# A change to a kernel

A Trainium2 kernel in Tile for eight cores. Each change is traced through the code before it is run; then its result is given, and at the end why.

## The inputs

From the reference program:

~~~python
D_MODEL = 1024
BATCH = 1
SEQ = 512
DEPTH = 1
CHUNK = 64
HEAD_DIM = 64
SWA_Q_HEADS = 8
SWA_KV_HEADS = 2
SWA_WINDOW = 128
SWA_WIN_CHUNKS = SWA_WINDOW // CHUNK
FOX_HEADS = 8
FOX_BLOCK = 128
MEM_LEN = 256
MEM_HEADS = 4
MEM_HEAD_DIM = D_MODEL // MEM_HEADS
D_FF = 2816
N_BRANCH = 2
ROPE_THETA = 10000.0
LN_EPS = 1e-5
NEG_INF = -1e30
ALPHA = (2.0 * DEPTH) ** 0.25
BETA = (8.0 * DEPTH) ** -0.25
SWA_Q = SWA_Q_HEADS * HEAD_DIM
SWA_KV = SWA_KV_HEADS * HEAD_DIM
FOX_W = FOX_HEADS * HEAD_DIM
IN_SIZES = (SWA_Q, SWA_KV, SWA_KV, FOX_W, FOX_W, FOX_W, FOX_HEADS, N_BRANCH * D_MODEL)
kernel_name = "hybrid_swa_sink_fox_macaron_deepnorm_layer"
~~~

The reference program's inputs, by name, type and shape, before any split over the cores:

~~~text
x: bfloat16 [1, 512, 1024]
mem: bfloat16 [1, 256, 1024]
ffn1_w_gate: bfloat16 [1, 1024, 2816]
ffn1_w_up: bfloat16 [1, 1024, 2816]
ffn1_w_down: bfloat16 [1, 2816, 1024]
ln1_g: bfloat16 [1, 1024]
ln1_b: bfloat16 [1, 1024]
mix_w_in: bfloat16 [1, 1024, 4360]
mix_b_gate: bfloat16 [1, 2, 1024]
mix_b_forget: bfloat16 [1, 8]
swa_sinks: bfloat16 [1, 8]
mix_w_branch_swa: bfloat16 [1, 512, 1024]
mix_w_branch_fox: bfloat16 [1, 512, 1024]
mix_w_out: bfloat16 [1, 1024, 1024]
ln2_g: bfloat16 [1, 1024]
ln2_b: bfloat16 [1, 1024]
mem_w_q: bfloat16 [1, 1024, 1024]
mem_w_k: bfloat16 [1, 1024, 1024]
mem_w_v: bfloat16 [1, 1024, 1024]
mem_w_o: bfloat16 [1, 1024, 1024]
ln3_g: bfloat16 [1, 1024]
ln3_b: bfloat16 [1, 1024]
ffn2_w_gate: bfloat16 [1, 1024, 2816]
ffn2_w_up: bfloat16 [1, 1024, 2816]
ffn2_w_down: bfloat16 [1, 2816, 1024]
ln4_g: bfloat16 [1, 1024]
ln4_b: bfloat16 [1, 1024]
~~~

## The kernel

This version passes the check below. Lines that stand in the diff are not repeated here, as marked.

~~~python
import numpy as np
import ml_dtypes
import concourse.bass as bass
import concourse.tile as tile
from concourse import mybir
BF = mybir.dt.bfloat16
F32 = mybir.dt.float32
ACT = mybir.ActivationFunctionType
ALU = mybir.AluOpType
AX = mybir.AxisListType
GROUP = [list(range(8))]
CORES = ("core_a", "core_b", "hbm")
ALPHA = 2.0 ** 0.25
EPS = 1e-5
NEG = -1e30
SYNC = mybir.DependencyInfo(mybir.DependencyClass.Sync, mybir.DependencyReason.DATA)
LN_SET, EXP_SET, SILU_SET = "natural_log_exp_and_others", "exp_and_others", "silu_and_others"
def input_shard_spec():
    return {
        "ffn1_w_gate": (None, None, CORES),
        "ffn1_w_up": (None, None, CORES),
        "ffn1_w_down": (None, CORES, None),
        "ffn2_w_gate": (None, None, CORES),
        "ffn2_w_up": (None, None, CORES),
        "ffn2_w_down": (None, CORES, None),
        "mem_w_k": (None, None, CORES),
        "mem_w_v": (None, None, CORES),
    }
def _constants():
    bf = ml_dtypes.bfloat16
    pos = np.arange(512, dtype=np.float64)
    inv = 10000.0 ** (-np.arange(32, dtype=np.float64) / 32)
    ang = pos[None, :] * np.tile(inv, 2)[:, None]
    rope = np.tile(np.stack([np.cos(ang), np.sin(ang)], axis=1), (2, 1, 1)).astype(bf)
    ident = np.eye(128)
    rot = np.zeros((128, 128))
    for m in range(128):
        if m % 64 < 32:
            rot[m + 32, m] = -1.0
        else:
            rot[m - 32, m] = 1.0
    causal = np.where(np.arange(128)[None, :] <= np.arange(128)[:, None], 0.0, NEG)
# ... lines 43 to 49 stand in the diff
    return rope, mats, pick.astype(bf)
def kernel(tc, ins, outs):
    nc = tc.nc
    out = outs[0]
    pid = nc.partition_id()
    rope_np, mats_np, pick_np = _constants()
    rope_d = nc.inline_tensor(rope_np, name="rope_table")
    mats_d = nc.inline_tensor(mats_np, name="mats_table")
    pick_d = nc.inline_tensor(pick_np, name="pick_table")
    V, S, T, G = nc.vector, nc.scalar, nc.tensor, nc.gpsimd
    def after(dma, inst):
        tc.add_manual_dep(dma.ins, inst.ins.name, SYNC, reason="keep the DMA queues short")
    E = mybir.EngineType
    with tc.sbuf_pool(name="sb", bufs=1) as sb, tc.psum_pool(name="ps", bufs=1) as ps, \
            tc.manual_schedule(engines={E.PE, E.Activation, E.DVE, E.SP}):
        def bank(name="pb", dt=F32, cols=512):
            return ps.tile([128, cols], dt, tag="pb", bufs=8, name=name)
# ... lines 67 to 77 stand in the diff
            wd = sb.tile([128, 3, 1024], BF, tag="wd", name=f"wd{n}")
            res = []
            for hf in range(2):
                for w, k in ((wg, "gate"), (wu, "up")):
                    res.append(nc.sync.dma_start(out=w[:, 4 * hf:4 * hf + 4, :], in_=ins[f"ffn{n}_w_{k}"][0].rearrange("(k p) f -> p k f", p=128)[:, 4 * hf:4 * hf + 4, :]))
            d = ins[f"ffn{n}_w_down"]
            res.append(nc.sync.dma_start(out=wd[:, 0:2, :], in_=d[0, 0:256, :].rearrange("(k p) f -> p k f", p=128)))
            res.append(nc.sync.dma_start(out=wd[0:96, 2, :], in_=d[0, 256:352, :]))
            return wg, wu, wd, res
# ... lines 87 to 101 stand in the diff
        for j, cols in enumerate(((768 + 64 * pid, 1280 + 64 * pid), (64 * pid, 512 + kvh), (1792 + 64 * pid, 640 + kvh))):
            for b in range(2):
# ... lines 104 to 109 stand in the diff
        nc.sync.dma_start(out=memtok[:], in_=ins["mem"][0].rearrange("(m p) d -> p m d", p=128))
        memw = sb.tile([128, 2, 8, 128], BF, tag="memw", name="memw")
        for i, k in enumerate(("mem_w_k", "mem_w_v")):
            nc.sync.dma_start(out=memw[:, i], in_=ins[k][0].rearrange("(p k) f -> p k f", k=8))
        wgt = sb.tile([128, 8, 256], BF, name="wgt")
        nc.sync.dma_start(out=wgt[:], in_=w_in[:, :, bass.ds(2312 + 256 * pid, 256)])
        memT = sb.tile([128, 8, 256], BF, tag="memT", name="memT")
        wbr = sb.tile([128, 8, 1024], BF, name="wbr")
        nc.sync.dma_start(out=wbr[0:64], in_=ins["mix_w_branch_fox"][0].rearrange("(h p) f -> p h f", p=64))
        warm = sb.tile([128, 512], BF, name="warm")
        V.memset(warm[:], 0.0)
        ones = sb.tile([128, 128], BF, name="ones")
        V.memset(ones[:], 1.0 / 1024)
        one8 = sb.tile([8, 1], F32, name="one8")
        V.memset(one8[:], 1.0)
        eps1 = sb.tile([128, 1], F32, name="eps1")
        V.memset(eps1[:], EPS)
        eps4 = sb.tile([128, 1], F32, name="eps4")
# ... lines 128 to 133 stand in the diff
            p = bank("pw")
            for i in range(n):
                T.matmul(p[:], warm[:, 0:128], warm[:], start=True, stop=True)
        S.preload_act_table_set(SILU_SET)
        spin(7)
        xT = xx[:, 1].rearrange("p a b -> p (a b)").rearrange("p (k t) -> p k t", k=8)
        for t in range(4):
            pk = [bank("xtp", BF), bank("xtp", BF)]
            for k in range(8):
# ... lines 143 to 149 stand in the diff
        def ffn_hidden(xin, wg, wu, n, between=lambda: None):
            h = sb.tile([128, 3, 512], BF, tag="h", name=f"h{n}")
            acc = {}
            def part(f, kk):
                for i, wt in enumerate((wg, wu)):
                    if (f, i) not in acc:
                        acc[f, i] = bank("pgu")
                    for k in kk:
                        T.matmul(acc[f, i][0:FT[f], :], wt[:, k, f * 128:f * 128 + FT[f]], xin(k), start=k == 0, stop=k == 7)
            def glu(f):
                w = FT[f]
                s = sb.tile([128, 512], F32, tag="silu", bufs=2, name="silu")
                S.activation(s[0:w, :], acc[f, 0][0:w, :], ACT.Silu)
                return V.scalar_tensor_tensor(out=h[0:w, f, :], in0=s[0:w, :], scalar=0.5, in1=acc[f, 1][0:w, :], op0=ALU.mult, op1=ALU.mult)
            part(0, range(4))
            part(1, range(4))
            part(0, range(4, 8))
            glu(0)
            part(1, range(4, 8))
            glu(1)
            extra = between()
            part(2, range(8))
# ... lines 172 to 178 stand in the diff
            for i, (a, b) in enumerate(PIECES):
                banks = {}
                stagger = [f for f in range(2)] if i == 0 else []
                for dt in range(a, b) if i == 0 else ():
                    banks[dt] = bank("pd")
                    for f in stagger:
                        T.matmul(banks[dt][:], wd[:, f, dt * 128:(dt + 1) * 128], h[:, f, :], start=f == 0, stop=False)
                for dt in range(a, b):
                    dst = send[i][:, :, (dt - a) * 64:(dt - a + 1) * 64]
                    view = lambda p: p.rearrange("p (s t) -> p s t", t=64)
                    if dt < 7:
                        p = banks[dt] if i == 0 else bank("pd")
                        for f in range(len(stagger), 3):
                            w = FT[f]
                            T.matmul(p[:], wd[0:w, f, dt * 128:(dt + 1) * 128], h[0:w, f, :], start=f == 0, stop=f == 2)
                        if dt % 2:
                            S.copy(dst, view(p[:]))
                        else:
                            V.tensor_copy(dst, view(p[:]))
                    else:
                        for c in range(2):
                            p = bank("pd")
                            for f, w in enumerate(FT):
                                T.matmul(p[:, 0:256], wd[0:w, f, dt * 128:(dt + 1) * 128], h[0:w, f, 256 * c:256 * c + 256], start=f == 0, stop=f == 2)
                            if c:
                                fin = V.tensor_copy(dst[:, 4:8], view(p[:, 0:256]))
                            else:
                                S.copy(dst[:, 0:4], view(p[:, 0:256]))
            with tc.collective(replica_groups=GROUP, shared_outs=[y[:] for y in recv], sems=len(PIECES)) as cc:
                for i in range(len(PIECES)):
# ... lines 209 to 246 stand in the diff
                fin = V.tensor_tensor(out=xo[:, sl], in0=u[:, sl], in1=vrep[:, vi + 1, sl], op=ALU.add)
# ... lines 248 to 261 stand in the diff
                inc = cc.remote_dma_broadcast_einops(xg[:, c].rearrange("p r a t -> p r (a t)"), xo[:, 4 * c:4 * c + 4].rearrange("p a t -> p (a t)"),
                                                     remote_sem=cc.sems[c], repeat="R p f -> S p R f")
                cc.wait_inc(cc.sems[c], inc, acquire=[xg[:, c]])
        def vectors():
            vp = bank("vp", BF)
            T.transpose(vp[:, 0:66], vrow[0:66, :], ident[0:66, 0:66])
            vec = sb.tile([128, 66], F32, name="vec")
            V.tensor_copy(vec[:], vp[:, 0:66])
            bgh = sb.tile([128, 2], F32, name="bgh")
            V.tensor_scalar(out=bgh[:], in0=vec[:, 64:66], scalar1=0.5, scalar2=None, op0=ALU.mult)
            vrep = sb.tile([128, 8, 8, 64], BF, name="vrep")
            for i in range(8):
                G.tensor_copy(vrep[:, i], vec[:, 8 * i:8 * i + 8].unsqueeze(2).to_broadcast([128, 8, 64]))
            sink = sb.tile([128, 1], F32, name="sink")
            V.tensor_copy(sink[:], sinkb[:])
            nsink = sb.tile([128, 1], F32, name="nsink")
            V.tensor_scalar(out=nsink[:], in0=sinkb[:], scalar1=-1.0, scalar2=None, op0=ALU.mult)
            bfor32 = sb.tile([8, 1], F32, name="bfor32")
            V.tensor_copy(bfor32[:], bfor[:])
            return vec, bgh, vrep, sink, nsink, bfor32
        h1, (vec, bgh, vrep, sink, nsink, bfor32) = ffn_hidden(lambda k: xT[:, k, :], wg1, wu1, 1, vectors)
        yrecv, y_last = ffn_down(h1, wd1, 1)
        after(nc.sync.dma_start(out=wbr[64:128], in_=ins["mix_w_branch_swa"][0].rearrange("(h p) f -> p h f", p=64)), y_last)
        for k in range(0, 8, 2):
            p = bank("mtp", BF)
            for kk in range(2):
                for m in range(2):
                    T.transpose(p[:, (2 * kk + m) * 128:(2 * kk + m + 1) * 128], memtok[:, m, bass.ds(k + kk, 128, 8)], ident)
            if k % 4:
# ... lines 291 to 297 stand in the diff
        fz = sb.tile([8, 64], F32, name="fz")
        fa = sb.tile([8, 64], F32, name="fa")
        S.activation(fa[:], pf[0:8, 0:64], ACT.Abs, bias=bfor32[:])
        S.activation(fa[:], fa[:], ACT.Exp, scale=-1.0)
        S.activation(fa[:], fa[:], ACT.Ln, bias=1.0)
        V.tensor_scalar(out=fz[:], in0=pf[0:8, 0:64], scalar1=bfor32[:], scalar2=None, op0=ALU.add)
        fl = sb.tile([8, 64], F32, name="fl")
        V.scalar_tensor_tensor(out=fl[:], in0=fz[:], scalar=0.0, in1=fa[:], op0=ALU.min, op1=ALU.subtract)
        V.tensor_tensor_scan(out=fz[:], data0=one8[:].to_broadcast([8, 64]), data1=fl[:], initial=0.0, op0=ALU.mult, op1=ALU.add)
        fsend = sb.tile([8, 2, 64], BF, name="fsend")
# ... lines 308 to 323 stand in the diff
        with tc.collective(replica_groups=GROUP, shared_outs=[x1g[:], fg[:], kvm[:]], sems=4) as cc:
            gather_halves(cc, x1g, x1)
            inc = cc.remote_dma_broadcast_einops(fg[:].rearrange("p r b t -> p r (b t)"), fsend[:].rearrange("p b t -> p (b t)"), remote_sem=cc.sems[2], repeat="R p f -> S p R f")
            cc.wait_inc(cc.sems[2], inc, acquire=[fg[:]])
            inc = cc.remote_dma_broadcast_einops(kvm[:], kvs[:], remote_sem=cc.sems[3], repeat="R p f -> S p R f")
            cc.wait_inc(cc.sems[3], inc, acquire=[kvm[:]])
        x1r = lambda k: x1g[:, k // 4, :, k % 4, :]
        def project(p, j, hf):
            for k in range(4 * hf, 4 * hf + 4):
                T.matmul(p[:], wmix[:, k, j].rearrange("p a d -> p (a d)"), x1r(k), start=k == 0, stop=k == 7)
        lo, hi = slice(0, 64), slice(64, 128)
        pB = bank("pB")
        project(pB, 1, 0)
        pQ, pK = bank("pQ"), bank("pK")
        def project_fox(kk):
            for k in kk:
                T.matmul(pQ[lo, :], wmix[:, k, 0, 0, :], x1r(k), start=k == 0, stop=k == 7)
                T.matmul(pK[hi, :], wmix[:, k, 0, 1, :], x1r(k), start=k == 0, stop=k == 7)
        project_fox(range(4))
        project(pB, 1, 1)
        tot = sb.tile([8, 8], F32, name="tot")
        V.tensor_tensor(out=tot[:], in0=fg[:, :, 0, 63], in1=fg[:, :, 1, 63], op=ALU.add)
        pre = sb.tile([8, 9], F32, name="pre")
        V.memset(pre[:, 0:1], 0.0)
        V.tensor_tensor_scan(out=pre[:, 1:9], data0=one8[:].to_broadcast([8, 8]), data1=tot[:], initial=0.0, op0=ALU.mult, op1=ALU.add)
        for i in range(2):
            V.tensor_copy(crow[32 * i:32 * i + 8, :].rearrange("p (r t) -> p r t", r=8), fg[:, :, i, :])
        pp = sb.tile([8, 8], BF, name="pp")
        V.tensor_copy(pp[:], pre[:, 0:8])
        V.tensor_copy(crow[64:72, :].rearrange("p (r t) -> p r t", r=8), pp[:].unsqueeze(2).to_broadcast([8, 8, 64]))
        V.tensor_tensor(out=crow[96:104, :].rearrange("p (r t) -> p r t", r=8), in0=pre[:, 0:8].unsqueeze(2).to_broadcast([8, 8, 64]),
                        in1=pp[:].unsqueeze(2).to_broadcast([8, 8, 64]), op=ALU.subtract)
        braw = sb.tile([128, 512], BF, name="braw")
        S.copy(braw[:], pB[:])
        project_fox(range(4, 8))
        pc = bank("pc")
        T.matmul(pc[:], pick[:], crow[:], start=True, stop=True)
        prot = bank("prot")
        T.matmul(prot[:], rotm, braw[:], start=True, stop=True)
        qf = sb.tile([64, 512], BF, name="qf")
        kf = sb.tile([64, 512], BF, name="kf")
        ra = sb.tile([128, 512], F32, tag="silu", bufs=2, name="ra")
        V.tensor_tensor(out=ra[:], in0=pB[:], in1=rope[:, 0, :], op=ALU.mult)
        S.copy(qf[:], pQ[lo, :])
        V.tensor_copy(kf[:], pK[hi, :])
        crep = sb.tile([128, 512], F32, name="crep")
        crep_last = S.copy(crep[:], pc[:])
        rb = sb.tile([128, 512], F32, tag="silu", bufs=2, name="rb")
        V.tensor_tensor(out=rb[:], in0=prot[:], in1=rope[:, 1, :], op=ALU.mult)
        qr = sb.tile([64, 512], BF, name="qr")
        kr = sb.tile([64, 512], BF, name="kr")
        G.tensor_tensor(out=qr[:], in0=ra[lo, :], in1=rb[lo, :], op=ALU.add)
        wout = sb.tile([128, 8, 1024], BF, tag="xx", name="wout")
        src = ins["mix_w_out"][0].rearrange("(k p) f -> p k f", p=128)
        for k in (0, 4):
            after(nc.sync.dma_start(out=wout[:, k:k + 4], in_=src[:, k:k + 4]), crep_last)
# ... lines 380 to 391 stand in the diff
            qi = slice(128 * i, 128 * i + 128)
            if i:
                T.matmul(p[:, 0:128 * i], qf[:, qi], kf[:, 0:128 * i], start=True, stop=True)
            T.matmul(p[:, qi], qf[:, qi], kf[:, qi], start=True, stop=False)
            T.matmul(p[:, qi], ident, causal, start=False, stop=True)
# ... lines 397 to 421 stand in the diff
        s0 = fox_scores(0)
        fox_exp(3, s3)
        V.tensor_tensor(out=kr[:], in0=ra[hi, :], in1=rb[hi, :], op=ALU.add)
        fox_exp(2, s2)
# ... lines 426 to 432 stand in the diff
            n = 128 * (i + 1) - lo_k
            c = 192 * (i % 2)
# ... lines 435 to 499 stand in the diff
        gr = sb.tile([128, 16, 64], BF, tag="memT", name="gr")
        oh = sb.tile([128, 8, 64], BF, name="oh")
        with tc.collective(replica_groups=GROUP, shared_outs=[gr[:], oh[:]], sems=2) as cc:
            inc = cc.remote_dma_broadcast_einops(oh[:], ot[:].rearrange("p (s t) -> p s t", s=8), remote_sem=cc.sems[1], rearrange="R p S f -> S p R f")
            cc.wait_inc(cc.sems[1], inc, acquire=[oh[:]])
            inc = cc.remote_dma_broadcast_einops(gr[:].rearrange("p (r b) t -> p r (b t)", b=2), gsend[:].rearrange("p s b t -> p s (b t)"), remote_sem=cc.sems[0], rearrange="R p S f -> S p R f")
            cc.wait_inc(cc.sems[0], inc, acquire=[gr[:]])
        m1 = sb.tile([128, 8, 64], F32, tag="silu", bufs=2, name="m1")
        m2 = sb.tile([128, 8, 64], F32, tag="silu", bufs=2, name="m2")
        mT = sb.tile([128, 8, 64], BF, name="mT")
        for c in range(2):
            pbs, pbf = bank("pbs"), bank("pbf")
            for dt in range(4):
                for h in range(8):
                    for p, r in ((pbf, lo), (pbs, hi)):
                        T.matmul(p[:, dt * 64:(dt + 1) * 64], wbr[r, h, (4 * c + dt) * 128:(4 * c + dt + 1) * 128], oh[r, h, :], start=h == 0, stop=h == 7)
            sl = slice(4 * c, 4 * c + 4)
            for b, (p, m) in enumerate(((pbs, m1), (pbf, m2))):
                m_last = V.scalar_tensor_tensor(out=m[:, sl], in0=gr[:, 8 * b + 4 * c:8 * b + 4 * c + 4, :], scalar=1.0, in1=p[:, 0:256].rearrange("p (a t) -> p a t", a=4), op0=ALU.add, op1=ALU.mult)
            V.tensor_tensor(out=mT[:, sl], in0=m1[:, sl], in1=m2[:, sl], op=ALU.add)
        after(nc.sync.dma_start(out=wqo[:, 0, 4:8], in_=wq_src[:, 4:8]), m_last)
        for k in (0, 4):
# ... lines 522 to 543 stand in the diff
        V.tensor_scalar(out=qm[:, 4:8].rearrange("p a t -> p (a t)"), in0=pqm[1][:, 0:256], scalar1=1.0 / 16, scalar2=None, op0=ALU.mult)
        mm = sb.tile([128, 2], F32, name="mm")
        ml = sb.tile([128, 2], F32, name="ml")
        pm = sb.tile([128, 2, 256], BF, name="pm")
        pmt = sb.tile([128, 2, 2, 128], BF, name="pmt")
        pom = [bank("pom0"), bank("pom1")]
        om = sb.tile([128, 8, 64], BF, name="om")
        psm = [bank("psm0"), bank("psm1")]
        ptm = [bank("ptm0", BF), bank("ptm1", BF)]
        for a in range(2):
            for i in range(2):
                for hf in range(2):
                    T.matmul(psm[a][64 * hf:64 * hf + 64, 0:256], qm[:, 4 * a + 2 * hf + i, :], kvm[:, 4 * a + 2 * hf + i, 0:256], start=i == 0, stop=i == 1)
            V.tensor_reduce(out=mm[:, a:a + 1], in_=psm[a][:, 0:256], axis=AX.X, op=ALU.max, negate=True)
            S.activation(pm[:, a, :], psm[a][:, 0:256], ACT.Exp, bias=mm[:, a:a + 1], accum_out=ml[:, a:a + 1])
        for a in range(2):
            V.reciprocal(ml[:, a:a + 1], ml[:, a:a + 1])
            V.tensor_scalar(out=pm[:, a, :], in0=pm[:, a, :], scalar1=ml[:, a:a + 1], scalar2=None, op0=ALU.mult)
            for m in range(2):
                T.transpose(ptm[a][:, m * 128:(m + 1) * 128], pm[:, a, 128 * m:128 * m + 128], ident)
            if a:
                S.copy(pmt[:, a].rearrange("p m q -> p (m q)"), ptm[a][:, 0:256])
            else:
                V.tensor_copy(pmt[:, a].rearrange("p m q -> p (m q)"), ptm[a][:, 0:256])
        for a in range(2):
            for h in (2 * a, 2 * a + 1):
                for c in range(2):
                    i = 2 * h + c
                    for m in range(2):
                        T.matmul(pom[a][:, (i % 4) * 64:(i % 4 + 1) * 64], kvm[:, i, 256 + 128 * m:384 + 128 * m],
                                 pmt[:, a, m, 64 * (h % 2):64 * (h % 2) + 64], start=m == 0, stop=m == 1)
            if a:
# ... lines 576 to 582 stand in the diff
        S.preload_act_table_set(SILU_SET)
        spin(6)
        h2, _ = ffn_hidden(lambda k: x3g[:, k // 4, :, k % 4, :], wg2, wu2, 2)
        y2recv, _ = ffn_down(h2, wd2, 2)
        x4t = sb.tile([64, 2, 512], BF, tag="memw", name="x4t")
        def to_tokens(c, x):
            p = bank("px", BF)
            for i in range(4):
                T.transpose(p[0:64, 128 * i:128 * i + 128], x[:, 4 * c + i, :], ident)
            if c:
# ... lines 593 to 599 stand in the diff
            for hf in range(2):
                inc = cc.remote_dma_broadcast_einops(og[hf], x4t[:, hf, :], remote_sem=cc.sems[hf], repeat="R p f -> S p R f")
                cc.wait_inc(cc.sems[hf], inc, acquire=[og[hf]])
        for hf in range(2):
            nc.sync.dma_start(out=out[0].rearrange("(r p) f -> p r f", r=8)[:, :, 512 * hf:512 * hf + 512], in_=og[hf])
~~~

## The check

Each version is built for the chip and then run in the instruction-level simulator with its race detector on. The run must end, and the outputs must be finite and agree with the reference within bounds. A version can fail by a data race, a semaphore race, a deadlock, NaN or inf, wrong values, a read of memory that it has not written, or a refusal by the build. The simulator fills memory that was never written with NaN and refuses most reads of bytes that still belong to an earlier tile. Tile gives a tile its slot at its first write; tiles of one tag take their slots in the order in which the code first writes them, while other ready work may be reordered; a deadlock over slots is found when the kernel is built.

## Change 1, to the kernel above

~~~diff
--- before.py
+++ after.py
@@ -43,7 +43,11 @@
     q, k = np.arange(128)[:, None] // 64, np.arange(192)[None, :] // 64 - 1
     band = np.where((k <= q) & (k >= q - 1), 0.0, NEG)
     first = np.where(band[:, 64:] == 0.0, 0.0, NEG)
-    mats = np.concatenate([ident, rot, causal, band, first], axis=1).astype(bf)
+    res = []
+    for a in (ALPHA, 2 * ALPHA):
+        h = np.float64(bf(a))
+        res += [ident * h, ident * np.float64(bf(a - h))]
+    mats = np.concatenate([ident, rot, causal, band, first] + res, axis=1).astype(bf)
     pick = np.zeros((8, 128, 128))
     for c in range(8):
         pick[c, c::32, :] = -8.0
@@ -67,11 +71,13 @@
         xx = sb.tile([128, 2, 4, 1024], BF, tag="xx", name="xx")
         xtok = xx[:, 0]
         mats = sb.tile([128, mats_np.shape[1]], BF, name="mats")
-        S.dma_start(out=mats[:], in_=mats_d[:, :])
+        S.dma_start(out=mats[:, 0:128], in_=mats_d[:, 0:128])
         for t, e in ((0, nc.sync), (1, nc.sync), (2, S), (3, nc.sync)):
             e.dma_start(out=xtok[:, t, :], in_=ins["x"][0, t * 128:(t + 1) * 128, :])
         ident, rotm, causal = mats[:, 0:128], mats[:, 128:256], mats[:, 256:384]
         band, first = mats[:, 384:576], mats[:, 576:704]
+        alpha1 = [mats[:, 704 + 128 * i:832 + 128 * i] for i in range(2)]
+        alpha2 = [mats[:, 960 + 128 * i:1088 + 128 * i] for i in range(2)]
         def load_ffn(n, gates=None):
             wg = sb.tile([128, 8, 352], BF, tag="wg", name=f"wg{n}")
             wu = sb.tile([128, 8, 352], BF, tag="wu", name=f"wu{n}")
@@ -87,15 +93,7 @@
         wg1, wu1, wd1, _ = load_ffn(1)
         vrow = sb.tile([80, 128], BF, name="vrow")
         NV = ["ln1_g", "ln1_b", "ln2_g", "ln2_b", "ln3_g", "ln3_b", "ln4_g", "ln4_b"]
-        for i, n in enumerate(NV):
-            nc.sync.dma_start(out=vrow[8 * i:8 * i + 8, :], in_=ins[n][0].rearrange("(k p) -> k p", p=128))
         bfor = sb.tile([8, 1], BF, name="bfor")
-        nc.sync.dma_start(out=bfor[:], in_=ins["mix_b_forget"].rearrange("o h -> h o"))
-        nc.sync.dma_start(out=vrow[64:66, :], in_=ins["mix_b_gate"][0].rearrange("n (k p) -> (n k) p", p=128)[bass.ds(pid * 2, 2), :])
-        sinkb = sb.tile([128, 1], BF, name="sinkb")
-        nc.sync.dma_start(out=sinkb[:], in_=ins["swa_sinks"][0:1, bass.ds(pid, 1)].partition_broadcast(128))
-        pick = sb.tile([128, 128], BF, name="pick")
-        nc.sync.dma_start(out=pick[:], in_=pick_d[bass.ds(pid, 1), :, :].rearrange("o h m -> h (o m)"))
         w_in = ins["mix_w_in"][0].rearrange("(k p) f -> p k f", p=128)
         wmix = sb.tile([128, 8, 3, 2, 64], BF, name="wmix")
         kvh = (pid >> 2) * 64
@@ -104,6 +102,12 @@
                 nc.sync.dma_start(out=wmix[:, :, j, b, :], in_=w_in[:, :, bass.ds(cols[b], 64)])
         wfor = sb.tile([128, 8, 8], BF, name="wfor")
         nc.sync.dma_start(out=wfor[:], in_=w_in[:, :, 2304:2312])
+        nc.sync.dma_start(out=vrow[64:66, :], in_=ins["mix_b_gate"][0].rearrange("n (k p) -> (n k) p", p=128)[bass.ds(pid * 2, 2), :])
+        sinkb = sb.tile([128, 1], BF, name="sinkb")
+        nc.sync.dma_start(out=sinkb[:], in_=ins["swa_sinks"][0:1, bass.ds(pid, 1)].partition_broadcast(128))
+        pick = sb.tile([128, 128], BF, name="pick")
+        nc.sync.dma_start(out=pick[:], in_=pick_d[bass.ds(pid, 1), :, :].rearrange("o h m -> h (o m)"))
+        nc.sync.dma_start(out=mats[:, 128:], in_=mats_d[:, 128:])
         rope = sb.tile([128, 2, 512], BF, name="rope")
         nc.sync.dma_start(out=rope[:], in_=rope_d[:, :, :])
         memtok = sb.tile([128, 2, 1024], BF, tag="memtok", name="memtok")
@@ -128,6 +132,13 @@
         V.memset(eps4[:], 4 * EPS)
         psb = sb.tile([128, 4, 256], BF, name="psb")
         G.memset(psb[:], 0.0)
+        vf1 = sb.tile([128, 4, 128], BF, name="vf1")
+        vs1 = sb.tile([128, 4, 128], BF, name="vs1")
+        vsp = sb.tile([128, 4, 128], BF, name="vsp")
+        G.memset(vf1[:], 1.0)
+        G.memset(vs1[:], 1.0)
+        G.memset(vsp[:], 1.0)
+        G.memset(vsp[0:64, :, 64:128], 0.0)
         crow = sb.tile([128, 512], BF, name="crow")
         G.memset(crow[:], 0.0)
         def spin(n):
@@ -143,7 +154,10 @@
                 T.transpose(pk[k // 4][:, k % 4 * 128:(k % 4 + 1) * 128], xtok[:, t, k * 128:(k + 1) * 128], ident)
             S.copy(xT[:, 0:4, t * 128:(t + 1) * 128], pk[0][:].rearrange("p (k t) -> p k t", k=4))
             V.tensor_copy(xT[:, 4:8, t * 128:(t + 1) * 128], pk[1][:].rearrange("p (k t) -> p k t", k=4))
-            spin(3 if t < 3 else 2)
+            spin(1)
+        for i, n in enumerate(NV):
+            S.dma_start(out=vrow[8 * i:8 * i + 8, :], in_=ins[n][0].rearrange("(k p) -> k p", p=128))
+        S.dma_start(out=bfor[:], in_=ins["mix_b_forget"].rearrange("o h -> h o"))
         xown = sb.tile([128, 8, 64], BF, name="xown")
         V.tensor_copy(xown[:], xT[:, :, bass.ds(pid * 64, 64)])
         FT = [128, 128, 96]
@@ -172,7 +186,7 @@
             glu(2)
             S.preload_act_table_set(LN_SET)
             return h, extra
-        PIECES = [(0, 3), (3, 6), (6, 7), (7, 8)]
+        PIECES = [(0, 4), (4, 6), (6, 7), (7, 8)]
         def ffn_down(h, wd, n):
             send = [sb.tile([128, 8, (b - a) * 64], BF, tag=f"ys{i}", name=f"ys{i}") for i, (a, b) in enumerate(PIECES)]
             recv = [sb.tile([128, 8, (b - a) * 64], BF, tag=f"yr{i}", name=f"yr{i}") for i, (a, b) in enumerate(PIECES)]
@@ -209,38 +223,44 @@
                     inc = cc.remote_dma_broadcast_einops(recv[i][:], send[i][:], remote_sem=cc.sems[i], rearrange="R p S f -> S p R f")
                     cc.wait_inc(cc.sems[i], inc, acquire=[recv[i][:]])
             return recv, fin
-        def layer_norm(zpart, parts, vi, eps, name, on_half=lambda c, x: None, spins=8):
+        def layer_norm(parts, zpart, vi, eps, name, on_half=lambda c, x: None, fill=lambda: spin(8)):
             z = sb.tile([128, 8, 64], F32, tag="z", name="z")
             zb = sb.tile([128, 8, 2, 64], BF, tag="zb", name="zb")
             pst, pmean = bank("pst"), bank("pmean")
-            def stats(a, b):
+            src = []
+            for i, (a, b) in enumerate(parts):
+                p = zpart(a, b).rearrange("p (a t) -> p a t", t=64)
+                src.append((a, b, p))
+                V.tensor_copy(zb[:, a:b, 0, :], p)
+                if b == 8:
+                    V.tensor_tensor(out=zb[:, a:b, 1, :], in0=zb[:, a:b, 0, :], in1=zb[:, a:b, 0, :], op=ALU.mult)
+                else:
+                    S.activation(zb[:, a:b, 1, :], zb[:, a:b, 0, :], ACT.Square)
+            for a, b in parts:
                 for k in range(a, b):
                     T.matmul(pmean[:, 0:64], ones[:], zb[:, k, 0, :], start=k == 0, stop=k == 7)
                     T.matmul(pst[:, 0:128], ones[:], zb[:, k].rearrange("p a t -> p (a t)"), start=k == 0, stop=k == 7)
-            todo = []
-            for a, b in parts:
-                zpart(z, a, b)
-                V.tensor_copy(zb[:, a:b, 0, :], z[:, a:b, :])
-                S.activation(zb[:, a:b, 1, :], z[:, a:b, :], ACT.Square)
-                todo.append((a, b))
-            for a, b in todo:
-                stats(a, b)
+            fill()
             msq = sb.tile([128, 64], F32, tag="msq", name="msq")
             S.activation(msq[:], pmean[:, 0:64], ACT.Square)
+            mean = sb.tile([128, 64], F32, tag="mean", name="mean")
+            V.tensor_copy(mean[:], pst[:, 0:64])
             xo = sb.tile([128, 8, 64], BF, name=name)
             u = sb.tile([128, 8, 64], BF, tag="lnu", name="lnu")
             sh = [128, 4, 64]
             hv = [slice(0, 4), slice(4, 8)]
-            center = lambda sl: V.tensor_tensor(out=z[:, sl], in0=z[:, sl], in1=pst[:, 0:64].unsqueeze(1).to_broadcast(sh), op=ALU.subtract)
-            center(hv[0])
+            def center(half):
+                for a, b, p in src:
+                    if (a >= 4) == half:
+                        V.tensor_tensor(out=z[:, a:b], in0=p, in1=mean[:].unsqueeze(1).to_broadcast([128, b - a, 64]), op=ALU.subtract)
+            center(False)
             var = sb.tile([128, 64], F32, tag="var", name="var")
             V.tensor_tensor(out=var[:], in0=pst[:, 64:128], in1=msq[:], op=ALU.subtract)
             V.tensor_scalar(out=var[:], in0=var[:], scalar1=0.0, scalar2=None, op0=ALU.max)
             rstd = sb.tile([128, 64], F32, tag="rstd", name="rstd")
             S.activation(rstd[:], var[:], ACT.Ln, bias=eps[:])
             S.activation(rstd[:], rstd[:], ACT.Exp, scale=-0.5)
-            center(hv[1])
-            spin(spins)
+            center(True)
             for c, sl in enumerate(hv):
                 V.tensor_tensor(out=u[:, sl], in0=z[:, sl], in1=rstd[:].unsqueeze(1).to_broadcast(sh), op=ALU.mult)
                 V.tensor_tensor(out=u[:, sl], in0=u[:, sl], in1=vrep[:, vi, sl], op=ALU.mult)
@@ -248,14 +268,17 @@
                 on_half(c, xo)
             return xo, fin
         def ffn_residual(xres, recv):
-            def zpart(z, a, b):
-                p = bank("pr")
-                n = (b - a) * 64
+            banks = {}
+            for a, b in PIECES:
+                banks[a] = bank("pr")
+                for i in range(2):
+                    T.matmul(banks[a][:, 0:(b - a) * 64], alpha1[i], xres[:, a:b].rearrange("p a t -> p (a t)"), start=i == 0, stop=False)
+            def zpart(a, b):
+                p = banks[a][:, 0:(b - a) * 64]
                 y = recv[PIECES.index((a, b))]
                 for r in range(8):
-                    T.matmul(p[:, 0:n], ident, y[:, r, :], start=r == 0, stop=r == 7)
-                V.scalar_tensor_tensor(out=z[:, a:b].rearrange("p a t -> p (a t)"), in0=xres[:, a:b].rearrange("p a t -> p (a t)"), scalar=ALPHA,
-                                       in1=p[:, 0:n], op0=ALU.mult, op1=ALU.add)
+                    T.matmul(p, ident, y[:, r, :], start=False, stop=r == 7)
+                return p
             return zpart
         def gather_halves(cc, xg, xo):
             for c in range(2):
@@ -291,7 +314,16 @@
                 S.copy(memT[:, k:k + 2, :].rearrange("p a m -> p (a m)"), p[:])
             else:
                 V.tensor_copy(memT[:, k:k + 2, :].rearrange("p a m -> p (a m)"), p[:])
-        x1, x1_last = layer_norm(ffn_residual(xown, yrecv), PIECES, 0, eps1, "x1")
+        kvs = sb.tile([128, 512], BF, name="kvs")
+        pkv, pv2 = bank("pkv"), bank("pv2")
+        def memory_kv():
+            for k in range(8):
+                T.matmul(pkv[:, 0:256], memw[:, 0, k, :], memT[:, k, :], start=k == 0, stop=k == 7)
+            for m in range(2):
+                for k in range(8):
+                    T.matmul(pv2[:, m * 128:(m + 1) * 128], memT[:, k, m * 128:(m + 1) * 128], memw[:, 1, k, :], start=k == 0, stop=k == 7)
+        resid1 = ffn_residual(xown, yrecv)
+        x1, x1_last = layer_norm(PIECES, resid1, 0, eps1, "x1", fill=memory_kv)
         pf = bank("pf")
         for k in range(8):
             T.matmul(pf[0:8, 0:64], wfor[:, k, :], x1[:, k, :], start=k == 0, stop=k == 7)
@@ -308,16 +340,9 @@
         V.tensor_copy(fsend[:, 0, :], fz[:])
         V.tensor_tensor(out=fsend[:, 1, :], in0=fz[:], in1=fsend[:, 0, :], op=ALU.subtract)
         S.preload_act_table_set(EXP_SET)
-        kvs = sb.tile([128, 512], BF, name="kvs")
-        pkv = bank("pkv")
-        for k in range(8):
-            T.matmul(pkv[:, 0:256], memw[:, 0, k, :], memT[:, k, :], start=k == 0, stop=k == 7)
         S.copy(kvs[:, 0:256], pkv[:, 0:256])
-        pv2 = bank("pv2")
-        for m in range(2):
-            for k in range(8):
-                T.matmul(pv2[:, m * 128:(m + 1) * 128], memT[:, k, m * 128:(m + 1) * 128], memw[:, 1, k, :], start=k == 0, stop=k == 7)
         V.tensor_copy(kvs[:, 256:512], pv2[:, 0:256])
+        spin(4)
         x1g = sb.tile([128, 2, 8, 4, 64], BF, tag="xg", name="x1g")
         fg = sb.tile([8, 8, 2, 64], BF, name="fg")
         kvm = sb.tile([128, 8, 512], BF, name="kvm")
@@ -380,12 +405,11 @@
         wqo = sb.tile([128, 2, 8, 1024], BF, name="wqo")
         wq_src, wo_src = [ins[n][0].rearrange("(k p) f -> p k f", p=128) for n in ("mem_w_q", "mem_w_o")]
         nc.sync.dma_start(out=wqo[:, 0, 0:4], in_=wq_src[:, 0:4])
-        def softmax(i, pscore, cols, n, mask, nm, ls, init, dst):
+        def softmax(i, pscore, cols, n, mask, nm, init, dst):
             tt = sb.tile([128, 512], F32, tag="tt", bufs=3, name="tt")
             V.tensor_tensor_reduce(out=tt[:, 0:n], in0=pscore[:, cols:cols + n], in1=mask, scale=-0.125, scalar=init, op0=ALU.add, op1=ALU.min, accum_out=nm[:, i:i + 1])
-            S.activation(dst, tt[:, 0:n], ACT.Exp, scale=-1.0, bias=nm[:, i:i + 1], accum_out=ls[:, i:i + 1])
+            S.activation(dst, tt[:, 0:n], ACT.Exp, scale=-1.0, bias=nm[:, i:i + 1])
         nmf = sb.tile([128, 4], F32, name="nmf")
-        lsf = sb.tile([128, 4], F32, name="lsf")
         pj = [sb.tile([128, 128 * (i + 1)], BF, name=f"pj{i}") for i in range(4)]
         def fox_scores(i):
             p = bank("psf")
@@ -397,25 +421,47 @@
             return p
         def fox_exp(i, p):
             n = 128 * (i + 1)
-            softmax(i, p, 0, n, crep[:, 0:n], nmf, lsf, 3e38, pj[i][:])
-        def fox_norm(i):
-            V.reciprocal(lsf[:, i:i + 1], lsf[:, i:i + 1])
-            V.tensor_scalar(out=pj[i][:], in0=pj[i][:], scalar1=lsf[:, i:i + 1], scalar2=None, op0=ALU.mult)
-        def fox_values(i, vec_copy):
+            softmax(i, p, 0, n, crep[:, 0:n], nmf, 3e38, pj[i][:])
+        def fox_transpose(i, vec_copy):
             n = 128 * (i + 1)
-            qi = slice(128 * i, n)
             pt = bank("ptf", BF)
             for t in range(i + 1):
                 T.transpose(pt[:, 128 * t:128 * t + 128], pj[i][:, 128 * t:128 * t + 128], ident)
-            ptj = sb.tile([128, 512], BF, tag="ptj", bufs=4, name="ptj")
+            ptj = sb.tile([128, 512], BF, tag="ptj", bufs=6, name="ptj")
             if vec_copy:
                 V.tensor_copy(ptj[:, 0:n], pt[:, 0:n])
             else:
                 S.copy(ptj[:, 0:n], pt[:, 0:n])
-            def pv():
-                for t in range(i + 1):
-                    T.matmul(po[lo, qi], vtok[:, t, 0:64], ptj[:, 128 * t:128 * t + 128], start=t == 0, stop=t == i)
-            return pv
+            return ptj
+        def fox_values(i, p, ptj):
+            c = 128 * (i % 2)
+            for t in range(i + 1):
+                T.matmul(p[:, c:c + 128], vf1[:, t, :], ptj[:, 128 * t:128 * t + 128], start=t == 0, stop=t == i)
+        def swa_transpose(h, vec_copy):
+            pt = bank("pts", BF)
+            for i in (2 * h, 2 * h + 1):
+                for b in range(2):
+                    T.transpose(pt[:, 256 * (i % 2) + 128 * b:256 * (i % 2) + 128 * b + 128], psb[:, i, 128 * b:128 * b + 128], ident)
+            ptj = sb.tile([128, 512], BF, tag="ptj", bufs=6, name="ptj")
+            if vec_copy:
+                V.tensor_copy(ptj[:], pt[:])
+            else:
+                S.copy(ptj[:], pt[:])
+            return ptj
+        def swa_values(i, p, ptj):
+            c = 128 * (i % 2)
+            for b, v in enumerate((vsp[:, max(i - 1, 0), :], vs1[:, i, :])):
+                T.matmul(p[:, c:c + 128], v, ptj[:, 2 * c + 128 * b:2 * c + 128 * b + 128], start=b == 0, stop=b == 1)
+        ot = sb.tile([128, 512], BF, name="ot")
+        inv = sb.tile([128, 512], F32, name="inv")
+        def normalise(p, h, r, other):
+            cols = slice(256 * h, 256 * h + 256)
+            V.reciprocal(inv[r, cols], p[other, 0:256])
+            V.tensor_tensor(out=ot[r, cols], in0=p[r, 0:256], in1=inv[r, cols], op=ALU.mult)
+        gsend = sb.tile([128, 8, 2, 64], BF, tag="memtok", name="gsend")
+        def gate_matmuls(p, b, kk):
+            for k in kk:
+                T.matmul(p[:], wgt[:, k, 128 * b:128 * b + 128], x1r(k), start=k == 0, stop=k == 7)
         s3 = fox_scores(3)
         s2 = fox_scores(2)
         s1 = fox_scores(1)
@@ -426,7 +472,6 @@
         pV = bank("pV")
         project(pV, 2, 0)
         nms = sb.tile([128, 4], F32, name="nms")
-        lss = sb.tile([128, 4], F32, name="lss")
         pss = [bank("pss0"), bank("pss1")]
         for i in range(4):
             lo_k = max(128 * i - 64, 0)
@@ -435,65 +480,45 @@
             T.matmul(pss[i // 2][:, c:c + n], qr[:, 128 * i:128 * i + 128], kr[:, lo_k:lo_k + n], start=True, stop=True)
         project(pV, 2, 1)
         fox_exp(1, s1)
-        fox_norm(3)
+        fox_exp(0, s0)
         for i in range(4):
             n = 192 if i else 128
-            softmax(i, pss[i // 2], 192 * (i % 2), n, band if i else first, nms, lss, nsink[:], psb[:, i, 256 - n:256])
+            softmax(i, pss[i // 2], 192 * (i % 2), n, band if i else first, nms, nsink[:], psb[:, i, 256 - n:256])
             if i == 1:
                 vsb = sb.tile([128, 512], BF, name="vsb")
                 S.copy(vsb[:], pV[:])
-                fox_norm(2)
-        ses = sb.tile([128, 4], F32, name="ses")
-        S.activation(ses[:], nms[:], ACT.Exp, bias=sink[:])
-        fox_exp(0, s0)
+        S.activation(psb[:, :, 0], nms[:], ACT.Exp, bias=sink[:])
+        t3 = fox_transpose(3, True)
+        t2 = fox_transpose(2, True)
+        pg0 = bank("pgt")
+        gate_matmuls(pg0, 0, range(4))
         pvt = bank("pvt", BF)
         for t in range(4):
             T.transpose(pvt[:, 128 * t:128 * t + 128], vsb[:, 128 * t:128 * t + 128], ident)
-        vtok = sb.tile([128, 4, 128], BF, name="vtok")
-        V.tensor_copy(vtok[:].rearrange("p t d -> p (t d)"), pvt[:])
-        V.tensor_tensor(out=lss[:], in0=lss[:], in1=ses[:], op=ALU.add)
-        V.reciprocal(lss[:], lss[:])
-        po, pos = bank("po"), bank("pos")
-        pv3 = fox_values(3, False)
-        pv2_ = fox_values(2, False)
-        for i in range(4):
-            V.tensor_scalar(out=psb[:, i, 64:256], in0=psb[:, i, 64:256], scalar1=lss[:, i:i + 1], scalar2=None, op0=ALU.mult)
-        fox_norm(1)
-        fox_norm(0)
-        gsend = sb.tile([128, 8, 2, 64], BF, tag="memtok", name="gsend")
-        def gate_matmuls(b):
-            p = bank("pgt")
-            for k in range(8):
-                T.matmul(p[:], wgt[:, k, 128 * b:128 * b + 128], x1r(k), start=k == 0, stop=k == 7)
-            return p
-        pts, pst = [], []
-        for h in range(2):
-            pt = bank("pts", BF)
-            for i in (2 * h, 2 * h + 1):
-                for b in range(2):
-                    T.transpose(pt[:, 256 * (i % 2) + 128 * b:256 * (i % 2) + 128 * b + 128], psb[:, i, 128 * b:128 * b + 128], ident)
-            pts.append(pt)
-        pv3()
-        pg0 = gate_matmuls(0)
-        for h in range(2):
-            ptj = sb.tile([128, 512], BF, tag="ptj", bufs=4, name="ptj")
-            if h:
-                V.tensor_copy(ptj[:], pts[h][:])
-            else:
-                S.copy(ptj[:], pts[h][:])
-            pst.append(ptj)
-        pv2_()
-        pv1 = fox_values(1, False)
-        pv0 = fox_values(0, True)
-        ot = sb.tile([128, 512], BF, name="ot")
-        for i in range(4):
-            for b in range(0 if i else 1, 2):
-                T.matmul(pos[hi, 128 * i:128 * i + 128], vtok[:, i - 1 + b, 64:128], pst[i // 2][:, 256 * (i % 2) + 128 * b:256 * (i % 2) + 128 * b + 128], start=b == (0 if i else 1), stop=b == 1)
-        pv1()
-        pv0()
-        pg1 = gate_matmuls(1)
-        V.tensor_copy(ot[lo, :], po[lo, :])
-        S.copy(ot[hi, :], pos[hi, :])
+        pv4 = pvt[:].rearrange("p (t d) -> p t d", t=4)
+        V.tensor_copy(vf1[:, :, 0:64], pv4[:, :, 0:64])
+        V.tensor_copy(vs1[:, :, 64:128], pv4[:, :, 64:128])
+        V.tensor_copy(vsp[64:128, :, 64:128], pv4[64:128, :, 64:128])
+        t1 = fox_transpose(1, False)
+        t0 = fox_transpose(0, False)
+        gate_matmuls(pg0, 0, range(4, 8))
+        u1 = swa_transpose(1, True)
+        u0 = swa_transpose(0, False)
+        pfB, pfA, psB, psA = bank("pfB"), bank("pfA"), bank("psB"), bank("psA")
+        fox_values(3, pfB, t3)
+        fox_values(2, pfB, t2)
+        fox_values(1, pfA, t1)
+        fox_values(0, pfA, t0)
+        normalise(pfB, 1, lo, hi)
+        swa_values(3, psB, u1)
+        swa_values(2, psB, u1)
+        swa_values(1, psA, u0)
+        swa_values(0, psA, u0)
+        normalise(pfA, 0, lo, hi)
+        normalise(psB, 1, hi, lo)
+        normalise(psA, 0, hi, lo)
+        pg1 = bank("pgt")
+        gate_matmuls(pg1, 1, range(8))
         for b, p in enumerate((pg0, pg1)):
             S.activation(gsend[:, :, b, :], p[:].rearrange("p (s t) -> p s t", s=8), ACT.Tanh, scale=0.5, bias=bgh[:, b:b + 1])
         S.preload_act_table_set(LN_SET)
@@ -522,22 +547,23 @@
             nc.sync.dma_start(out=wqo[:, 1, k:k + 4], in_=wo_src[:, k:k + 4])
         wg2, wu2, wd2, _ = load_ffn(2)
         HALVES = [(0, 4), (4, 8)]
-        def dense(xin, w, name):
+        def dense(xin, w, name, res=None):
             banks = [bank(name), bank(name)]
+            if res:
+                for c in range(2):
+                    for i in range(2):
+                        T.matmul(banks[c][:, 0:256], res[0][i], res[1][:, 4 * c:4 * c + 4].rearrange("p a t -> p (a t)"), start=i == 0, stop=False, skip_group_check=True)
             for kh in range(2):
                 for c in range(2):
                     for dt in range(4):
                         for k in range(4 * kh, 4 * kh + 4):
                             T.matmul(banks[c][:, dt * 64:(dt + 1) * 64], w[:, k, (4 * c + dt) * 128:(4 * c + dt + 1) * 128], xin[:, k, :],
-                                     start=k == 0 and dt == 0, stop=k == 7, skip_group_check=True)
+                                     start=k == 0 and dt == 0 and not res, stop=k == 7, skip_group_check=True)
             return banks
-        def dense_residual(xres, scale, xin, w, name):
-            banks = dense(xin, w, name)
-            def zpart(z, a, b):
-                V.scalar_tensor_tensor(out=z[:, a:b].rearrange("p a t -> p (a t)"), in0=xres[:, a:b].rearrange("p a t -> p (a t)"), scalar=scale,
-                                       in1=banks[a // 4][:, 0:256], op0=ALU.mult, op1=ALU.add)
-            return zpart
-        x2, _ = layer_norm(dense_residual(x1, 2 * ALPHA, mT, wout, "pout"), HALVES, 2, eps4, "x2")
+        def dense_residual(xres, diag, xin, w, name):
+            banks = dense(xin, w, name, (diag, xres))
+            return lambda a, b: banks[a // 4][:, 0:256]
+        x2, _ = layer_norm(HALVES, dense_residual(x1, alpha2, mT, wout, "pout"), 2, eps4, "x2")
         qm = sb.tile([128, 8, 64], BF, name="qm")
         pqm = dense(x2, wqo[:, 0], "pqm")
         S.activation(qm[:, 0:4].rearrange("p a t -> p (a t)"), pqm[0][:, 0:256], ACT.Copy, scale=1.0 / 16)
@@ -576,7 +602,7 @@
                 S.copy(om[:, 4:8].rearrange("p a t -> p (a t)"), pom[a][:, 0:256])
             else:
                 V.tensor_copy(om[:, 0:4].rearrange("p a t -> p (a t)"), pom[a][:, 0:256])
-        x3, _ = layer_norm(dense_residual(x2, ALPHA, om, wqo[:, 1], "pwo"), HALVES, 4, eps1, "x3")
+        x3, _ = layer_norm(HALVES, dense_residual(x2, alpha1, om, wqo[:, 1], "pwo"), 4, eps1, "x3")
         x3g = sb.tile([128, 2, 8, 4, 64], BF, tag="xg", name="x3g")
         with tc.collective(replica_groups=GROUP, shared_outs=[x3g[:]], sems=2) as cc:
             gather_halves(cc, x3g, x3)
@@ -593,7 +619,7 @@
                 V.tensor_copy(x4t[:, c, :], p[0:64, :])
             else:
                 S.copy(x4t[:, c, :], p[0:64, :])
-        layer_norm(ffn_residual(x3, y2recv), PIECES, 6, eps1, "x4", to_tokens)
+        layer_norm(PIECES, ffn_residual(x3, y2recv), 6, eps1, "x4", to_tokens)
         ogt = sb.tile([64, 2, 8, 512], BF, tag="xx", name="og")
         og = [ogt[:, i] for i in range(2)]
         with tc.collective(replica_groups=GROUP, shared_outs=[ogt[:]], sems=2) as cc:
~~~

### Trace

1. Hunks in order.
- Constants: `mats` gains four 128-column diagonals.
- The `mats` load is split; `vrow`, `bfor`, `sinkb` and `pick` loads move.
- New SBUF tiles `vf1`, `vs1`, `vsp`, filled by GpSimd.
- `spin(1)` per transpose round; vector loads go to the Activation queue.
- `PIECES` becomes `[(0, 4), (4, 6), (6, 7), (7, 8)]`.
- `layer_norm` keeps z in PSUM, adds `mean`, takes `fill`.
- `ffn_residual` holds four banks; the residual is added by matmul.
- Memory K/V matmuls move into the first `fill`.
- Softmax loses `accum_out`; values use ones columns; `ptj` gets `bufs=6`; `inv` is new, `vtok`, `lsf`, `lss`, `ses` go.
- `dense` takes `res`; the call sites follow.

2. Constant columns. 128+128+128+192+128 = 704. `alpha1` is 704:832 and 832:960, `alpha2` 960:1088 and 1088:1216. The loop appends high then low part of ALPHA, then of 2·ALPHA. The table is 1216 wide, and the loads 0:128 and 128: cover it, so every column has a writer under its own name.

3. Do the moved loads still precede their readers? `vrow` rows 0:64 come from eight DMAs of 8 rows, rows 64:66 from the gate load; `vectors()` reads 0:66 later in code. `bfor`, `sinkb`, `pick` are likewise written before any read. Tile generates the waits from the tile accesses, and this closes.

4. Residual groups. For piece (0,4) the first diagonal matmul has `start=i == 0` over 256 columns, the second adds, then eight `ident` matmuls with `start=False`, the last with `stop=r == 7`. Each piece has its own bank, so the first-matmul clear touches no other open group. In `dense`, `res` starts columns 0:256 and `start=... and not res` keeps every later matmul accumulating. The Trainium skill's PSUM page says a matmul without the first flag adds where the bit is set; all 256 columns were set.

5. Banks, eight slots. In the first norm: four `pr`, then `pmean` and `pst`, then `pkv`, `pv2` in `fill`: exactly eight. Could `pf` be stuck? It is first written after the norm, when `pr` has been read by `center(True)` and both statistics banks are read out; those reads do not depend on `pf`. The last norm uses four, two and one `pw`, then `px` after the centers. No cycle appears.

6. Norm arithmetic. `center(False)` takes (0,4), `center(True)` takes (4,6), (6,7), (7,8). Each subtraction has one PSUM input (`p`) and SBUF `mean`; the variance subtracts SBUF `msq` from PSUM `pst`. With HALVES the split is also 0 and 4. Squares and means both come from `zb`, so they agree. No operand is illegal here.

7. Fox values. `vf1` columns 0:64 hold values, 64:128 hold 1.0, so p rows 0:64 are weighted values and rows 64:128 the sums. i=3 uses columns 128:256 of `pfB`, i=2 uses 0:128, `normalise(pfB, 1, lo, hi)` writes 256:512: positions match. i=0 lands in `pfA` 0:128. The sum includes the maximal term, so the reciprocal stays finite.

8. SWA values and sink. Does column 0 corrupt a value? `S.activation(psb[:, :, 0], ...)` puts exp(sink - max) at key row 0 of block 0. `vsp[0:64, :, 64:128]` is 0.0, so values get nothing, while `vsp[:, :, 0:64]` is 1.0, so the sum gets the sink once. Softmax writes 64:256, or 128:256 at i=0; the rest of block 0 is the GpSimd zero. At i=0 `max(i-1,0)` picks finite rows weighted by zero. The result is the same formula as before.

9. Attention banks. s3, s2, s1, s0, `pV`, `pss0`, `pss1` are seven; the first `ptf` takes the eighth, the next takes a slot freed once its score is read. At the value stage `pg0` and four value banks are live, then `pg1`: six. `ptj` has t3, t2, t1, t0, u1, u0, six tiles for six slots. No slot deadlock.

10. SBUF space, since several untagged tiles were added to `sb`. Bytes per partition, running:
- xx 16384, mats 2432, wg and wu 11264, wd 6144: 36224.
- vrow 256, pick 256, bfor and sinkb 64, wmix 6144, wfor 128, rope 2048: 45120.
- memtok, memw, wgt, memT 16384, wbr 16384: 77888.
- warm 1024, ones 256, three small 96, psb 2048, vf1/vs1/vsp 3072, crow 1024, xown 1024: 86432.
- h 3072, silu 4096, ys 8192, yr 8192: 109984.
- z 2048, zb 2048, msq/mean/var/rstd 1024, x1 to x4 4096, lnu 1024: 120224.
- vec 288, vrep 8192, four small 128: 128832.
- fz, fa, fl, fsend 1024, kvs 1024, xg 8192, fg 2048, kvm 8192: 149312.
- tot, pre, pp 128, braw, qf, kf, crep, qr, kr 7168, wqo 32768: 189376.
- tt 6144, nmf and nms 64, pj 2560, ptj 6144: 204288.
- inv 2048, ot 1024, vsb 1024, oh 1024, mT 1024: 210432.
- qm, pm, pmt, om 4096, mm and ml 64: 214592.

11. Limit. The Trainium skill's SBUF page gives 224 KiB active less 16 KiB descriptor scratch, about 208 KiB = 212992. The new total exceeds that by 1600. Could the sum be overstated by shared tags? `pj0` to `pj3` have names only and are all live at once under `bufs=1`, so an untagged tile is keyed by its name, and x1 to x4 count separately. The earlier version: remove mats 1024, the three value tiles 3072, `inv` 2048, two `ptj` slots 2048, `mean` 256; add `vtok` 1024 and 96 of small tiles: 207264, which fits by 5728. The growth of 7328 is larger than that room.

12. Weighing. The data path, the accumulation groups and the eight banks close. The space total is the one place that does not, and it would be met at build time on every schedule. The doubt is the exact usable size, given only as about 208 KiB; the excess is 1600 bytes. The forecast is a refusal for lack of SBUF space.

Verdict before the run: the build refuses it (chance of passing: 42 in 100).

### Result

The version was refused by the build.

~~~text
ValueError: Not enough space for pool "sb" with 209.5625 kb per partition, max_allocated=0 in MemoryType.SB. There was 207.8740234375 kb per partition left
Pool allocated at kernel.py:76
~~~

## Trying a fix

Steps 10 and 11 found this: the 214592 bytes of step 10 are exactly the message's 209.5625 kb, against 207.8740234375 kb left. At least 1.69 kb must go; the change's `inv` holds 2048 bytes while both `silu` slots, of the same size, are idle.

~~~diff
--- before.py
+++ after.py
@@ -454,5 +454,5 @@
                 T.matmul(p[:, c:c + 128], v, ptj[:, 2 * c + 128 * b:2 * c + 128 * b + 128], start=b == 0, stop=b == 1)
         ot = sb.tile([128, 512], BF, name="ot")
-        inv = sb.tile([128, 512], F32, name="inv")
+        inv = sb.tile([128, 512], F32, tag="silu", bufs=2, name="inv")
         def normalise(p, h, r, other):
             cols = slice(256 * h, 256 * h + 256)
~~~

The total falls by 2048 to 212544 bytes, 207.5625 kb, about 319 bytes under the limit. In slot order `inv` follows `ra` and `rb`, whose last readers are the `qr` and `kr` additions, and precedes `m1` and `m2`, which come after the last `normalise`. No cycle over the two slots appears. What remains is the thin margin and whatever the early refusal hid in a large change: a bank deadlock, a race or a value outside its bound. Chance of passing: 80 in 100.

The patched version passed the check.

The run confirms that freeing 2048 bytes lets the build go on and that the rest passes; the patched version was not run on a chip. It is a cure, and no part of the change is undone. In the printed order the shared slots add no wait that was not already implied: the sliding-window softmaxes, which VectorE runs before it writes `inv`, already need `qr` and `kr`, and `m1` and `m2` already wait for `oh`, sent from `ot`. The `tt` tag, with slots of the same size, looks like another place, but no run tested it.

## Why change 1 failed

The rule is the code's allocation: each tag in `sb`, opened with `bufs=1`, keeps its own slots for the whole kernel, and an untagged tile counts under its own name. The limit comes from the build's message, not from the rounded figure of the trace. Before the change the total was 207264 bytes, so 5599 bytes of room protected these lines; the net growth of 7328 used up more than that.

On a chip. The build refuses this version, so no program exists and nothing reaches a chip.

The trace in hindsight. Steps 10 and 11 decided it. Step 11 is false on the limit: "about 208 KiB = 212992" should be 212863, so "exceeds that by 1600" should be 1729, and "fits by 5728" should be 5599. Step 12 repeats the error in "the excess is 1600 bytes". The result settles the doubt about the exact usable size. The refusal settles nothing about the arithmetic and bank claims of the other steps; the patched version, whose one difference is the tag of `inv`, passed the check with those lines.

To carry over. When a change adds tiles, tags or slots to an SBUF pool that is nearly full, or widens a tile there, add up the bytes per partition with padding, each tag at its largest tile times its slots. Compare them with a little less than 208 KiB, since 212863 bytes were left here.
